# Transformer layer with attention, pooling, routed experts and a gated embedding

A Trainium2 kernel in raw Bass, and a series of changes to it. Each change is traced through the code, then its result is given.

The sync, scalar, pool, vector and tensor engines each run their own stream in one block, and semaphores order every hand-over between them. Most weights pass through `ring`, eight slots of 4096 floats per partition: the sync engine reloads a slot once `ring_free` or, in further passes, `more_free` shows that it was given back, and the tensor engine reads it once the slot's own count has risen. Three units of the first expert quad bypass the ring and go to `early_place`. The tensor engine forms projections, scores, attention and the mixed output in eight PSUM banks, which the scalar and vector engines copy out, and banks 0 to 3 carry the residual sum on into the expert part. The 32 experts are handled in quads of four, two quads per step, each with gather, gate, up, down and scatter, and further passes run only when an expert has more than 32 tokens.

## The inputs

The reference program's inputs, by name, type and shape:

~~~text
x: float32 [1, 256, 1024]
p: float32 [1, 1, 256, 256]
g_mix: float32 [1, 1024]
w_in: float32 [1, 1024, 2048]
w_pool: float32 [1, 4, 128, 128]
pool_scale: float32 [1, 512]
w_out: float32 [1, 1024, 1024]
rel_bias: float32 [32, 8]
g_ffn: float32 [1, 1024]
w_r1: float32 [1, 1024, 4]
b_r1: float32 [1, 4]
w_r2: float32 [1, 4, 1024, 8]
b_r2: float32 [1, 4, 8]
w_gate: float32 [1, 4, 8, 1024, 512]
w_up: float32 [1, 4, 8, 1024, 512]
w_down: float32 [1, 4, 8, 512, 1024]
g_ple: float32 [1, 1024]
w_ple_proj: float32 [1, 256, 1024]
w_ple_gate: float32 [1, 1024, 1024]
g_final: float32 [1024]
~~~

## The kernel

This version passes the check below. Parts that the changes do not touch are left out, as marked.

~~~python
from contextlib import ExitStack
import numpy as np
import concourse.bass as bass
from concourse import mybir
F32 = mybir.dt.float32
I32 = mybir.dt.int32
ALU = mybir.AluOpType
ACT = mybir.ActivationFunctionType
AX = mybir.AxisListType.X
P = 128
SEQ = 256
TILES = SEQ // P
D = 1024
HEADS, HEAD_DIM = 8, 64
D_ATTN = HEADS * HEAD_DIM
GROUPS, GROUP_EXPERTS, D_EXPERT = 4, 8, 512
EXPERTS = GROUPS * GROUP_EXPERTS
QUAD = 4
SLOTS = 32
QUADS_PER_STEP = 2
STEPS = EXPERTS // QUAD // QUADS_PER_STEP
PASSES = SEQ // SLOTS
D_PLE = 256
POOL_WINDOWS = (2, 4, 8, 16)
POOL_GROUPS = len(POOL_WINDOWS)
PAD = 16
BUCKETS, MAX_DIST = 32, 128
EPS = 1e-6
MASKED = -1e30
RING = 8
UNIT = 4096
W_IN_UNITS, W_OUT_UNITS, QUAD_UNITS = 4, 2, 12
EARLY = (4, 2, 6)
FIRST_EXPERT_UNIT = W_IN_UNITS + W_OUT_UNITS - len(EARLY)
STEP_UNITS = QUADS_PER_STEP * QUAD_UNITS
STEP_USES = STEP_UNITS // RING
EXPERT_UNITS = STEPS * STEP_UNITS
BIAS_ROW = 384
NO_SLOT = 1000.0
PIECES = ((0, 0, 512, 0), (0, 512, 1024, 1), (1, 0, 512, 2), (1, 512, 768, 3), (1, 768, 1024, 0))
PLE_BANKS = ((4, 5), (6, 4))
C_IDENT, C_FLIP, C_EARLIER, C_ONES, C_SLOT, C_FIRST, C_EDGE = 0, 128, 256, 384, 512, 544, 576
C_KEPT = C_EDGE + POOL_GROUPS * PAD
def layer_kernel(nc, a, out):
    with ExitStack() as ctx:
        def sbuf(name, cols, dt=F32, rows=P):
            return ctx.enter_context(nc.sbuf_tensor(name, [rows, cols], dt))
        def sem(name):
            return ctx.enter_context(nc.semaphore(name))
        ring = ctx.enter_context(nc.sbuf_tensor("ring", [P, RING, UNIT], F32))
        x_sb = ctx.enter_context(nc.sbuf_tensor("x_sb", [P, TILES, D], F32))
        h_sb = ctx.enter_context(nc.sbuf_tensor("h_sb", [P, TILES, D], F32))
        hT = ctx.enter_context(nc.sbuf_tensor("hT", [P, 8, SEQ], F32))
# ... lines 54 to 58 left out
        gains = ctx.enter_context(nc.sbuf_tensor("gains", [P, 3, 8], F32))
        g_final = sbuf("g_final_sb", D)
        consts = sbuf("consts", C_KEPT)
        w_pool = ctx.enter_context(nc.sbuf_tensor("w_pool_sb", [P, POOL_GROUPS, P], F32))
        pool_scale = sbuf("pool_scale_sb", POOL_GROUPS)
        router = ctx.enter_context(nc.sbuf_tensor("router", [P, 8, GROUPS + EXPERTS], F32))
# ... lines 65 to 72 left out
        row_max = ctx.enter_context(nc.sbuf_tensor("row_max", [P, HEADS, TILES], F32))
        neg_max = ctx.enter_context(nc.sbuf_tensor("neg_max", [P, HEADS, TILES], F32))
        row_sum = ctx.enter_context(nc.sbuf_tensor("row_sum", [P, TILES, HEADS], F32))
        row_inv = ctx.enter_context(nc.sbuf_tensor("row_inv", [P, TILES, HEADS], F32))
        routing = sbuf("routing", 12 * TILES * EXPERTS)
        tiny = ctx.enter_context(nc.sbuf_tensor("tiny", [P, 16, TILES], F32))
        ranks = ctx.enter_context(nc.sbuf_tensor("ranks", [P, TILES, EXPERTS], F32))
# ... lines 80 to 129 left out
        psum = ctx.enter_context(nc.psum_tensor("psum", [P, 8, 512], F32))
        bias_dram = nc.dram_tensor("bias_by_distance", [HEADS, BIAS_ROW], F32, kind="Internal").ap()
# ... lines 132 to 157 left out
        pT_ps, pT_sb, ple_ps, ple_sb = map(sem, ("pT_ps", "pT_sb", "ple_ps", "ple_sb"))
        open_ps, opened, final_x, gained, final_out, final_out_act = map(
            sem, ("gate_logits_ps", "gate_opened", "final_x", "gained", "final_out", "final_out_act"))
        names = ("selected", "sel_ready", "gath_ps", "xT_act", "xT_vec", "scat_ps", "scat_sb", "gate_ps", "silu_ready", "up_ps",
                 "hid_ready", "hidT_ps", "hidT_sb", "down_ps", "down_act", "down_vec", "scattered")
        early_in_0, early_in_1, early_in_2, early_in_3 = (sem(f"early_unit_in{i}") for i in range(4))
        x_added, copied_act = sem("x_added"), sem("copied_act")
        main_s = {n: sem("m_" + n) for n in names}
        more_s = {n: sem("o_" + n) for n in names}
        next_ranks = sem("next_ranks")
        w_in = a["w_in"][0].rearrange("(i p c) n -> i p (c n)", i=W_IN_UNITS, c=2)
        w_out = a["w_out"][0].rearrange("(i c p) n -> i p c n", i=W_OUT_UNITS, c=4)
        w_ple_gate = a["w_ple_gate"][0].rearrange("(j i p c) n -> j p i (c n)", j=2, i=2, c=2)
        w_ple = a["w_ple_proj"][0].rearrange("(c p) n -> p c n", p=P)
        w_gate, w_up = (a[n][0].rearrange("g (q e) (i p c) f -> (g q) i p e (c f)", e=QUAD, p=P, c=2)
                        for n in ("w_gate", "w_up"))
        w_down = a["w_down"][0].rearrange("g (q e) (i p) n -> (g q) i p e n", e=QUAD, p=P)
        x_dram = a["x"][0].rearrange("(t p) n -> t p n", p=P)
        out_dram = out[0].rearrange("(t p) n -> t p n", p=P)
        p_dram = a["p"][0, 0].rearrange("(t p) n -> p t n", p=P)
        def ring_position(u, first_quad):
            return FIRST_EXPERT_UNIT + u + (sum(early > u for early in EARLY) if first_quad else 0)
        def load_early(queue, which, experts, arrived):
            kind, part = divmod(EARLY[which], 4)
            for e in experts:
                places = early_place[which][e]
                n = 1024 // len(places)
                for i, place in enumerate(places):
                    queue.dma_start(place, (w_gate, w_up)[kind][0, part][:, e, n * i:n * i + n]).then_inc(arrived, 16)
        def broadcast(row):
            return row.rearrange("(o n) -> o n", o=1).broadcast_to([P, row.shape[0]])
        def unit(slot):
            return ring[:, slot, :]
        def expert_unit(slot):
            return unit(slot).rearrange("p (e n) -> p e n", e=QUAD)
        def squares(which, t):
            return 4 * which + 2 * t - (2 if which else 0)
        def sum_column(which, t, part):
            return 2 if part == 2 else 4 * which + 2 * t + part
        def half_of(v, t, half):
            return v[:, t, 512 * half:512 * half + 512]
        block = ctx.enter_context(nc.Block())
        @block.sync
        def _(sp):
# ... lines 202 to 204 left out
            with nc.allow_non_contiguous_dma(reason="512 pairs of values"):
                sp.dma_start(gains[:, 0, :].rearrange("p (i c) -> p i c", c=2),
                             a["g_mix"][0].rearrange("(i p c) -> p i c", i=4, c=2)).then_inc(gains_in, 16)
            sp.sem_inc(ring_free, RING)
            def load_w_in(i):
                sp.dma_start(unit(i), w_in[i]).then_inc(slot_in[i], 16)
            load_w_in(0)
            sp.dma_start(consts[:, P:], a["consts"][:, P:C_KEPT]).then_inc(consts_in, 16)
            sp.dma_start(v_area[0:BUCKETS, 0:SEQ], a["consts"][0:BUCKETS, C_KEPT:]).then_inc(early_in, 16)
            sp.dma_start(rel_bias[:, :], a["rel_bias"]).then_inc(early_in, 16)
            for i in range(1, W_IN_UNITS):
                load_w_in(i)
            sp.dma_start(w_pool[:, :, :], a["w_pool"][0].rearrange("g c d -> c g d")).then_inc(small_in, 16)
# ... lines 218 to 230 left out
            for i in range(W_OUT_UNITS):
                s = W_IN_UNITS + i
                sp.dma_start(unit(s).rearrange("p (c n) -> p c n", c=4), w_out[1 - i]).then_inc(slot_in[s], 16)
            def load_step(step, quad0, arrived, free, base, units=range(STEP_UNITS), first_quad=False):
                for u in units:
                    q, i = divmod(u, QUAD_UNITS)
                    kind, part = divmod(i, 4)
                    w = (w_gate, w_up, w_down)[kind]
                    position = ring_position(u, first_quad)
                    sp.wait_ge(free, step * STEP_UNITS + position - base + 1)
                    sp.dma_start(expert_unit(position % RING), w[bass.ds(quad0 + q, 1), part][0]
                                 ).then_inc(arrived[position % RING], 16)
            in_ring = [u for u in range(STEP_UNITS) if u not in EARLY]
            load_step(0, 0, slot_in, ring_free, 0, in_ring[:RING], True)
            sp.wait_ge(squared, squares(1, 1) + 2)
            load_early(sp, 1, (0,), early_in_1)
            sp.wait_ge(logitsT_ps, 1)
# ... lines 248 to 257 left out
            with sp.If(sp.value_load(most_int[0:1, 0:1], min_val=0, max_val=SEQ) > SLOTS):
                sp.wait_ge(ring_free, RING + FIRST_EXPERT_UNIT + EXPERT_UNITS)
                sp.sem_inc(more_free, RING)
                with sp.Fori(0, PASSES - 1) as again:
                    with sp.Fori(0, STEPS) as step:
                        load_step(again * STEPS + step, step * QUADS_PER_STEP, more_in, more_free, FIRST_EXPERT_UNIT)
                sp.wait_ge(more_free, RING + (PASSES - 1) * EXPERT_UNITS)
            for i in range(2):
                n = FIRST_EXPERT_UNIT + EXPERT_UNITS + i
                sp.wait_ge(ring_free, n + 1)
                sp.dma_start(unit(n % RING).rearrange("p (i n) -> p i n", i=2), w_ple_gate[i]
                             ).then_inc(slot_in[n % RING], 16)
            for t in range(TILES):
                for half in range(2):
                    sp.wait_ge(*((final_out_act, 1) if (t, half) == (1, 0) else (final_out, min(2 * t + half + 1, 3))))
                    sp.dma_start(out_dram[t][:, 512 * half:512 * half + 512], half_of(h_sb, t, half)
                                 ).then_inc(out_done, 16)
            sp.wait_ge(out_done, 16 * 2 * TILES)
        @block.scalar
        def _(act):
            warmed = [0]
            def load_table(func):
                i = warmed[0]
                warmed[0] += 1
                act.activation(warm[:, i:i + 1], eps[:, 0:1], func)
            def square(which, t, part, source, ready, at):
                act.wait_ge(ready, at)
                n = squares(which, t) + part
                if n:
                    act.wait_ge(squared, n)
                column = sum_column(which, t, part)
                act.activation(scratch[:, 0:source.shape[1]], source, ACT.Square,
                               accum_out=sum_sq[:, column:column + 1]).then_inc(squared, 1)
            def root_of(which, t):
                c = 2 * which + t
                if (which, t) == (0, 1):
                    act.wait_ge(squared_vec, 1)
                    part = eps[:, 0:1]
                else:
                    extra = int((which, t) == (3, 1))
                    act.wait_ge(squared, squares(which, t) + 2 + extra)
                    act.wait_ge(based, max(c, 1) + extra)
                    part = base[:, c:c + 1]
                column = sum_column(which, t, 2 if (which, t) == (3, 1) else 1)
                act.activation(root[:, c:c + 1], sum_sq[:, column:column + 1], ACT.Sqrt, scale=1.0 / D,
                               bias=part).then_inc(rooted, 1)
            def by_gain(which, dest, bank):
                for c in range(4):
                    last = act.activation(dest[:, c, :], psum[:, bank, P * c:P * c + P], ACT.Copy,
                                          scale=gains[:, which, c:c + 1])
                return last
            def turned_out(which, t, bank, dest):
                act.wait_ge(turned_ps, 4 * which + 2 * t + 1)
                by_gain(which, dest[:, 0:4, t * P:(t + 1) * P], bank).then_inc(turned_act, 1)
            act.wait_ge(vec, 1)
            load_table(ACT.Sqrt)
# ... lines 314 to 317 left out
            act.wait_ge(inverted, 2)
            act.activation(h_sb[:, 1, :], x_sb[:, 1, :], ACT.Copy, scale=rstd[:, 1:2]).then_inc(scaled[1], 1)
            act.wait_ge(gains_in, 16)
            for t in range(TILES):
# ... lines 322 to 331 left out
            def exponents(h):
                act.wait_ge(scored, h + 1)
                if h >= 2:
                    act.wait_ge(probs_ps, h - 1)
                for t in range(TILES):
                    lo, hi = (0, 128) if t == 0 else (128, 384)
                    act.activation(probs[h % 2][:, lo:hi], scores[h % 2][:, lo:hi], ACT.Exp,
                                   bias=neg_max[:, h, t:t + 1], accum_out=row_sum[:, t, h:h + 1]).then_inc(exped, 1)
            def head_pair_out(pair):
                act.wait_ge(attnT_ps, pair + 1)
                act.copy(mixT[:, pair, :], psum[:, 7, 256:512]).then_inc(attnT_sb, 1)
            exponents(0)
            exponents(1)
# ... lines 345 to 350 left out
                if h >= 2:
                    act.wait_ge(attn_ps, h - 1)
                act.copy(probsT[h % 2], psum[:, 6, 0:384]).then_inc(probs_sb, 1)
                if h % 2 == 0 and h >= 2:
                    head_pair_out(h // 2 - 1)
            load_table(ACT.Sqrt)
            act.wait_ge(attn_ps, HEADS)
            act.wait_ge(pT_ps, 1)
            act.copy(pT, psum[:, 6, :].rearrange("p (c t) -> p c t", c=2)).then_inc(pT_sb, 1)
            head_pair_out(HEADS // 2 - 1)
            def ple_out(t, half):
                act.wait_ge(ple_ps, 2 * t + half + 1)
                act.copy(ple[t][:, 512 * half:512 * half + 512], psum[:, PLE_BANKS[t][half], :]).then_inc(ple_sb, 1)
            act.wait_ge(later_gains_in, 32)
            for t in range(TILES):
                if t:
# ... lines 367 to 372 left out
            for t in range(TILES):
                act.wait_ge(turned_ps, 4 + 2 * t + 2)
                act.wait_ge(inverted, 2 + t + 1)
                act.activation(h_sb[:, t, :], h_sb[:, t, :], ACT.Copy, scale=rstd[:, 2 + t:3 + t]).then_inc(normed, 1)
            ple_out(0, 0)
            ple_out(0, 1)
# ... lines 379 to 385 left out
            def moe_step(step, s):
                for q in range(QUADS_PER_STEP):
                    n = step * QUADS_PER_STEP + q
                    act.wait_ge(s["gath_ps"], n * 2 + 1)
                    by_gain(1, xT[:, 0:4, :], 6).then_inc(s["xT_act"], 1)
                    act.wait_ge(s["gate_ps"], n + 1)
                    act.activation(silu, psum[:, 4, :], ACT.Silu).then_inc(s["silu_ready"], 1)
                    act.wait_ge(s["hidT_ps"], n + 1)
                    act.copy(hiddenT[:, :, :], psum[:, 4, :].rearrange("p (c s) -> p c s", c=4)
                             ).then_inc(s["hidT_sb"], 1)
                    act.wait_ge(s["down_ps"], n + 1)
                    act.copy(down_sb[:, 0:512], psum[:, 6, :]).then_inc(s["down_act"], 1)
# ... lines 398 to 417 left out
            for n, (t, lo, hi, bank) in enumerate(PIECES):
                act.wait_ge(open_ps, n + 1)
                act.wait_ge(inverted, 4 + t + 1)
                act.activation(h_sb[:, t, lo:hi], psum[:, bank, 0:hi - lo],
                               ACT.Sigmoid, scale=rstd[:, 4 + t:5 + t]).then_inc(opened, 1)
                if hi == D:
                    load_table(ACT.Sqrt)
# ... lines 425 to 434 left out
        def _(pool):
            pool.memset(pool_area[:, 0:3 * width].rearrange("p (g t) -> p g t", g=3 * POOL_GROUPS)[:, :, 0:PAD], 0.0
                        ).then_inc(padded, 1)
            pool.wait_ge(bias_row_ready, 2)
            pool.dma_start(bias_dram[:, :], bias_row).then_inc(bias_out, 16)
            pool.wait_ge(bias_out, 16)
# ... lines 441 to 476 left out
        def _(dve):
            steps = [0]
            def done(ins):
                steps[0] += 1
                ins.then_inc(vec, 1)
                dve.wait_ge(vec, steps[0])
# ... lines 483 to 485 left out
            def base_of(which, t):
                c = 2 * which + t
                dve.wait_ge(squared, squares(which, t) + 1)
                dve.tensor_scalar(base[:, c:c + 1], sum_sq[:, 2 * c:2 * c + 1], 1.0 / D, EPS, ALU.mult, ALU.add
                                  ).then_inc(based, 1)
            def invert(which, t):
                c = 2 * which + t
                dve.wait_ge(rooted, c + 1)
                dve.reciprocal(rstd[:, c:c + 1], root[:, c:c + 1]).then_inc(inverted, 1)
                dve.wait_ge(inverted, c + 1)
                return rstd[:, c:c + 1]
            def by_gain(which, dest, bank):
                return dve.tensor_tensor(dest, psum[:, bank, :].rearrange("p (c s) -> p c s", c=4),
                                         gains[:, which, 4:8].unsqueeze(2).broadcast_to([P, 4, P]), ALU.mult)
            def turned_out(which, t, bank, dest):
                dve.wait_ge(turned_ps, 4 * which + 2 * t + 2)
                by_gain(which, dest[:, 4:8, t * P:(t + 1) * P], bank).then_inc(turned_vec, 1)
# ... lines 503 to 523 left out
            def biased(h):
                dve.wait_ge(scores_ps, h + 1)
                if h >= 2:
                    dve.wait_ge(exped, 2 * (h - 1))
                for t in range(TILES):
                    lo, hi = (0, 128) if t == 0 else (128, 384)
                    done(dve.tensor_tensor_reduce(scores[h % 2][:, lo:hi], psum[:, 4 + h % 2, lo:hi],
                                                  bias_of[:, h, 256 - (hi - lo):256], 1.0, 3 * MASKED, ALU.add,
                                                  ALU.max, row_max[:, h, t:t + 1]))
                dve.tensor_scalar(neg_max[:, h, :], row_max[:, h, :], -1.0, None, ALU.mult).then_inc(scored, 1)
# ... lines 534 to 570 left out
            def row(i):
                return small[:, i, :, :]
            def spread(v, n):
                return v.unsqueeze(2).broadcast_to([P, TILES, n])
# ... lines 575 to 585 left out
            def one_hot(values, n, top, dest, scratch, inverse=False):
                done(dve.tensor_reduce(top, values, AX, ALU.max))
                done(dve.tensor_tensor(dest, values, spread(top, n), ALU.is_equal))
                done(dve.tensor_tensor(dest, dest, first[:, 0:n].unsqueeze(1).broadcast_to([P, TILES, n]), ALU.mult))
                done(dve.tensor_reduce(scratch, dest, AX, ALU.max))
                done(dve.tensor_tensor(dest, dest, spread(scratch, n), ALU.not_equal if inverse else ALU.is_equal))
# ... lines 592 to 628 left out
            def moe_step(step, quad0, s, moved_on=None, first_quad=False):
                if moved_on is not None:
                    dve.wait_ge(next_ranks, moved_on)
                for q in range(QUADS_PER_STEP):
                    n = step * QUADS_PER_STEP + q
                    e0 = (quad0 + q) * QUAD
                    def of_quad(v):
                        return v[:, :, bass.ds(e0, QUAD)].unsqueeze(3).broadcast_to([P, TILES, QUAD, SLOTS])
# ... lines 637 to 642 left out
                    dve.tensor_tensor(weighted, select, of_quad(gates), ALU.mult).then_inc(s["sel_ready"], 1)
                    dve.wait_ge(s["gath_ps"], n * 2 + 2)
                    by_gain(1, xT[:, 4:8, :], 7).then_inc(s["xT_vec"], 1)
                    dve.wait_ge(s["scat_ps"], n + 1)
# ... lines 647 to 675 left out
            for n, (t, lo, hi, _) in enumerate(PIECES):
# ... lines 677 to 685 left out
                elif hi < D:
                    dve.wait_ge(squared, squares(3, 1) + 2)
                    dve.wait_ge(based, 7)
                    column = sum_column(3, 1, 1)
                    dve.scalar_tensor_tensor(out=base[:, 7:8], in0=sum_sq[:, column:column + 1], scalar=1.0 / D,
                                             in1=base[:, 7:8], op0=ALU.mult, op1=ALU.add).then_inc(based, 1)
                else:
                    scale = invert(3, t)
# ... lines 694 to 698 left out
        def _(pe):
            def pairs(v, t, c):
                i, c2 = divmod(c, 2)
                return v[:, t, 256 * i + c2:256 * i + 256:2]
            def turn(which, t, source):
                for c in range(8):
                    if c % 4 == 0 and which == 1:
                        pe.wait_ge(summed, 2 * t + c // 4 + 1)
                    elif c % 4 == 0:
                        pe.wait_ge(*((summed, 4 + t + 1), (copied_act, t + 1))[c // 4])
                    last = pe.transpose(psum[:, 4 + 2 * t + c // 4, P * (c % 4):P * (c % 4) + P],
                                        pairs(source, t, c), ident)
                    if (which, t, c) == (1, 0, 0):
                        last.then_inc(ring_free, 1)
                    if c % 4 == 3:
                        last.then_inc(turned_ps, 1)
            def stay_warm(bank, n):
                for _ in range(n):
                    pe.matmul(psum[:, bank, 0:P], filler, filler, start=True, stop=True)
# ... lines 718 to 720 left out
            for t in range(TILES):
                pe.wait_ge(scaled[t], 1)
                for c in range(8):
                    last = pe.transpose(psum[:, 2 * t + c // 4, P * (c % 4):P * (c % 4) + P], pairs(h_sb, t, c), ident)
                    if c % 4 == 3:
                        last.then_inc(turned_ps, 1)
            pe.wait_ge(early_in, 32)
            pe.matmul(psum[0:HEADS, 7, 0:SEQ], rel_bias[:, :], bucket_of, start=True, stop=True).then_inc(bias_ps, 1)
            chunk_bank = {**{c: c // 2 for c in range(8)}, **{12 + g: 4 + g // 2 for g in range(4)}}
            order = [12, 13, 14, 15, 0, 1, 4, 5, 2, 3, 6, 7]
            w = [unit(i).rearrange("p (c n) -> p c n", c=2) for i in range(W_IN_UNITS)]
            def project(c, m):
                half = SEQ * (m % 2)
                return pe.matmul(psum[:, chunk_bank[m], half:half + SEQ], w[c // 2][:, c % 2, P * m:P * m + P],
                                 hT[:, c, :], start=(c == 0 and m % 2 == 0), stop=(c == 7), skip_group_check=True)
            def project_v(c, t):
                return pe.matmul(psum[:, 6 + t, :], hT[:, c, t * P:(t + 1) * P], w[c // 2][:, c % 2, 1024:1536],
                                 start=(c == 0), stop=(c == 7), skip_group_check=True)
            pe.wait_ge(turned_act, 2)
            pe.wait_ge(turned_vec, 2)
            for c in range(6):
                if c % 2 == 0:
                    pe.wait_ge(slot_in[c // 2], 16)
                for m in order:
                    project(c, m)
            pe.wait_ge(slot_in[3], 16)
            for i in range(0, 12, 2):
                for m in order[i:i + 2]:
                    for c in (6, 7):
                        last = project(c, m)
                last.then_inc(z_ps, 1)
            def score(h):
                r = HEAD_DIM * (h % 2)
                q_h, k_h = (v[r:r + HEAD_DIM, h // 2, :] for v in (qT, kT))
                if h >= 2:
                    pe.wait_ge(scored, h - 1)
                pe.matmul(psum[:, 4 + h % 2, 0:128], q_h[:, 0:P], k_h[:, 0:P], start=True, stop=True)
                pe.matmul(psum[:, 4 + h % 2, 128:384], q_h[:, P:], k_h, start=True, stop=True).then_inc(scores_ps, 1)
            def mix(c, t, first_one, last_one):
                w_c = unit(W_IN_UNITS + 1 - c // 4).rearrange("p (c n) -> p c n", c=4)[:, c % 4, :]
                for half in range(2):
                    last = pe.matmul(psum[:, 2 * t + half, :], mixT[:, c, t * P:(t + 1) * P],
                                     w_c[:, 512 * half:512 * half + 512], start=first_one, stop=last_one,
                                     skip_group_check=True)
                    if last_one:
                        last.then_inc(mix_ps, 1)
            def turn_probs(h):
                pe.wait_ge(exped, 2 * (h + 1))
                if h >= 1:
                    pe.wait_ge(probs_sb, h)
                for i in range(3):
                    last = pe.transpose(psum[:, 6, P * i:P * i + P], probs[h % 2][:, P * i:P * i + P], ident)
                    if h + i == 0:
                        last.then_inc(ring_free, 1)
                last.then_inc(probs_ps, 1)
            def turn_pair(pair):
                pe.wait_ge(attn_sb, pair + 1)
                for t in range(TILES):
                    last = pe.transpose(psum[:, 7, 256 + P * t:256 + P * t + P],
                                        h_sb[:, t, pair * P:(pair + 1) * P], flip)
                last.then_inc(attnT_ps, 1)
            def attend(h):
                pe.wait_ge(probs_sb, h + 1)
                if h % 2 == 0 and h >= 2:
                    pe.wait_ge(attnT_sb, h // 2)
                o = psum[:, 7, 0:256].rearrange("p (t h d) -> p t h d", t=TILES, h=2)
                values = v_sb[:, :, h * HEAD_DIM:(h + 1) * HEAD_DIM]
                head_first = pe.matmul(o[:, 0, h % 2, :], probsT[h % 2][:, 0:P], values[:, 0, :], start=True, stop=True)
                if h == POOL_GROUPS - 1:
                    head_first.then_inc(ring_free, 1)
                pe.matmul(o[:, 1, h % 2, :], probsT[h % 2][:, P:2 * P], values[:, 0, :], start=True, stop=False)
                pe.matmul(o[:, 1, h % 2, :], probsT[h % 2][:, 2 * P:], values[:, 1, :], start=False, stop=True
                          ).then_inc(attn_ps, 1)
            pe.wait_ge(z_vec, 2)
            pe.wait_ge(z_act, 4)
            score(0)
            score(1)
            for c in range(8):
                for t in range(TILES):
                    last = project_v(c, t)
                    if t == 0 and c % 2 == 0 and c > 0:
                        last.then_inc(ring_free, 1)
                    if c == 7:
                        last.then_inc(z_ps, 1)
            pe.wait_ge(small_in, 32)
            for g in range(POOL_GROUPS):
                pe.wait_ge(pooled, g + 1)
                pe.matmul(psum[:, g // 2, 256 * (g % 2):256 * (g % 2) + 256], w_pool[:, g, :],
                          (sum_a, sum_b)[g % 2][:, g, PAD:], start=True, stop=True).then_inc(pool_ps, 1)
            pe.wait_ge(slot_in[4], 16)
            pe.wait_ge(consts_in, 16)
            pe.wait_ge(z_vec, 3)
            for h in range(HEADS):
                turn_probs(h)
                if h % 2 == 0 and h >= 2:
                    turn_pair(h // 2 - 1)
                if h + 2 < HEADS:
                    score(h + 2)
                if h == 0:
                    pe.wait_ge(z_act, 5)
                    pe.wait_ge(pool_done, POOL_GROUPS)
                if h < 4:
                    for t in range(TILES):
                        mix(4 + h, t, h == 0, False)
                elif h in (4, 5):
                    pe.wait_ge(slot_in[5], 16)
                    pe.wait_ge(attnT_sb, h - 3)
                    for t in range(TILES):
                        mix(h - 4, t, False, False)
                elif h == 7:
                    mix(2, 0, False, False)
                attend(h)
            mix(2, 1, False, False)
            pe.wait_ge(p_in, 16)
            pe.wait_ge(probs_sb, HEADS)
            for c in range(2):
                for t in range(TILES):
                    last = pe.transpose(psum[:, 6, SEQ * c + P * t:SEQ * c + P * t + P],
                                        p_sb[:, t, c * P:(c + 1) * P], ident)
            last.then_inc(pT_ps, 1)
            turn_pair(3)
            pe.wait_ge(attnT_sb, 4)
            for t in range(TILES):
                mix(3, t, False, True)
            for t in range(TILES):
                if t:
                    pe.wait_ge(pT_sb, 1)
                    pe.wait_ge(attnT_sb, 4)
                turn(1, t, h_sb)
            def embed(t, half, c):
                last = pe.matmul(psum[:, PLE_BANKS[t][half], :], pT[:, c, t * P:(t + 1) * P],
                                 w_ple_sb[:, c, 512 * half:512 * half + 512], start=(c == 0), stop=(c == 1))
                if c == 1:
                    last.then_inc(ple_ps, 1)
            pe.wait_ge(w_ple_in, 16)
            pe.wait_ge(turned_act, 3)
            embed(0, 0, 0)
            embed(0, 0, 1)
            pe.wait_ge(router_ready, 1 + GROUPS)
            pe.wait_ge(turned_act, 4)
            pe.wait_ge(turned_vec, 4)
            for c in range(8):
                last = pe.matmul(psum[0:GROUPS + EXPERTS, 6, 0:SEQ], router[:, c, :], hT[:, c, :],
# ... lines 864 to 876 left out
            embed(1, 1, 1)
            def add_x(t, half):
                pe.matmul(psum[:, 2 * t + half, :], ident, half_of(x_sb, t, half), start=False, stop=False,
                          skip_group_check=True).then_inc(x_added, 1)
            add_x(0, 0)
            add_x(0, 1)
# ... lines 883 to 887 left out
            pe.matmul(psum[:, 7, 64:96], ones, taken[:, 0, :], start=True, stop=False)
            pe.matmul(psum[:, 7, 64:96], ones, taken[:, 1, :], start=False, stop=True).then_inc(rank_ps, 1)
            add_x(1, 0)
            pe.wait_ge(ple_sb, 2 * TILES)
            def moe_step(step, s, arrived, free, base, first_quad=False):
                def unit_in(u):
                    if first_quad and u in EARLY:
                        which = EARLY.index(u)
                        for arrived_early, n_parts in (((early_in_0, 4),), ((early_in_1, 4),),
                                                       ((early_in_2, 3), (early_in_3, 2)))[which]:
                            pe.wait_ge(arrived_early, 16 * n_parts)
                        return [[v[:, lo:lo + 512] for v in places for lo in range(0, v.shape[1], 512)]
                                for places in early_place[which]]
                    position = ring_position(u, first_quad)
                    pe.wait_ge(arrived[position % RING],
                               step * (16 * STEP_USES) + 16 * ((position - base) // RING + 1))
                    return [[expert_unit(position % RING)[:, e, lo:lo + 512] for lo in (0, 512)]
                            for e in range(QUAD)]
                def strips(bank, lhsT, w_u, part, start, stop, used_before):
                    for e in range(QUAD):
                        last = pe.matmul(psum[SLOTS * e:SLOTS * e + SLOTS, bank, :],
                                         lhsT[:, SLOTS * e:SLOTS * e + SLOTS], w_u[e][part],
                                         start=start, stop=stop, skip_group_check=True)
                        if used_before and e == 0:
                            last.then_inc(free, 1)
                    return last
                def gather(half, first_unit_used=False):
                    for c in range(4 * half, 4 * half + 4):
                        for t in range(TILES):
                            last = pe.matmul(psum[:, 6 + half, P * (c % 4):P * (c % 4) + P], pairs(h_sb, t, c),
                                             select[:, t, :, :], start=(t == 0), stop=(t == 1))
                            if first_unit_used and c % 4 + t == 0:
                                last.then_inc(free, 1)
                    return last
                for q in range(QUADS_PER_STEP):
                    n = step * QUADS_PER_STEP + q
                    pe.wait_ge(s["selected"], n + 1)
                    gather(0).then_inc(s["gath_ps"], 1)
                    if first_quad and q == 0:
                        add_x(1, 1)
                    pe.wait_ge(s["xT_act"], n + 1)
                    for kind, name in enumerate(("gate_ps", "up_ps")):
                        for i in range(4):
                            if (kind, i) == (0, 1):
                                gather(1, first_unit_used=True).then_inc(s["gath_ps"], 1)
                            if (kind, i) == (0, 2):
                                pe.wait_ge(s["sel_ready"], n + 1)
                                for t in range(TILES):
                                    last = pe.matmul(psum[:, 5, P * t:P * t + P], weighted[:, t, :, :], ident,
                                                     start=True, stop=True)
                                last.then_inc(s["scat_ps"], 1)
                                pe.wait_ge(s["xT_vec"], n + 1)
                            if (kind, i) == (1, 0):
                                pe.wait_ge(s["scat_sb"], n + 1)
                            u = q * QUAD_UNITS + 4 * kind + i
                            w_u = unit_in(u)
                            gives_back = 4 * kind + i > 1 and not (first_quad and u - 1 in EARLY)
                            for c2 in range(2):
                                last = strips(4 + kind, xT[:, 2 * i + c2, :], w_u, c2, i + c2 == 0,
                                              i == 3 and c2 == 1, gives_back and c2 == 0)
                        last.then_inc(s[name], 1)
                    pe.wait_ge(s["hid_ready"], n + 1)
                    for c in range(4):
                        last = pe.transpose(psum[:, 4, P * c:P * c + P], hidden[:, P * c:P * c + P], ident)
                        if c == 0:
                            last.then_inc(free, 1)
                    last.then_inc(s["hidT_ps"], 1)
                    pe.wait_ge(s["hidT_sb"], n + 1)
                    for i in range(4):
                        if i:
                            stay_warm(5, 8)
                        w_u = unit_in(q * QUAD_UNITS + 8 + i)
                        for half in range(2):
                            last = strips(6 + half, hiddenT[:, i, :], w_u, half, i == 0, i == 3,
                                          half == 0 and i > 0)
                    last.then_inc(s["down_ps"], 1)
                    pe.wait_ge(s["down_act"], n + 1)
                    pe.wait_ge(s["down_vec"], n + 1)
                    for t in range(TILES):
                        for half in range(2):
# ... lines 968 to 970 left out
                            if t + half == 0:
                                last.then_inc(free, 1)
                        last.then_inc(s["scattered"], 1)
            pe.wait_ge(normed, 2)
# ... lines 975 to 980 left out
                    with pe.Fori(0, STEPS) as step:
                        moe_step(again * STEPS + step, more_s, more_in, more_free, FIRST_EXPERT_UNIT)
                pe.nop()
            for t in range(TILES):
                turn(2, t, x_sb)
            w_g = []
            gate_positions = range(FIRST_EXPERT_UNIT + EXPERT_UNITS, FIRST_EXPERT_UNIT + EXPERT_UNITS + 2)
            for n in gate_positions:
                w_g.append(unit(n % RING).rearrange("p (c n) -> p c n", c=4))
            for n, (t, lo, hi, bank) in enumerate(PIECES):
                if n >= 4:
                    pe.wait_ge(opened, n - 3)
                pe.wait_ge(turned_act, 5 + t)
                pe.wait_ge(turned_vec, 5 + t)
                for c in range(8):
                    if n == 0 and c % 4 == 0:
                        at = gate_positions[c // 4]
                        pe.wait_ge(slot_in[at % RING], 16 * (at // RING + 1))
                    last = pe.matmul(psum[:, bank, 0:hi - lo],
                                     gateT[:, c, t * P:(t + 1) * P], w_g[c // 4][:, c % 4, lo:hi],
                                     start=(c == 0), stop=(c == 7))
                last.then_inc(open_ps, 1)
def constant_table():
    import math
# ... lines 1005 to 1020 left out
INPUTS = ["x", "p", "g_mix", "w_in", "w_pool", "pool_scale", "w_out", "rel_bias", "g_ffn", "w_r1", "b_r1", "w_r2",
          "b_r2", "w_gate", "w_up", "w_down", "g_ple", "w_ple_proj", "w_ple_gate", "g_final"]
def kernel(**inputs):
# ... lines 1024 to 1027 left out
    for name in [*INPUTS, "consts"]:
        array = constant_table() if name == "consts" else np.ascontiguousarray(inputs[name])
        arrays[f"in_{name}"] = array
        aps[name] = nc.dram_tensor(f"in_{name}", array.shape, mybir.dt.from_np(array.dtype), kind="ExternalInput").ap()
    out = nc.dram_tensor("out_x", (1, SEQ, D), F32, kind="ExternalOutput").ap()
# ... lines 1033 to 1036 left out
~~~

## The check

Each version is built for the chip and then run in the instruction-level simulator with its race detector on. The run must end, and the outputs must be finite and agree with the reference within bounds. A version can fail by a data race (a PSUM bank conflict among them), a semaphore race, a deadlock, NaN or inf, wrong values, a read of memory that it has not written, or a refusal by the build. The simulator fills memory that was never written with NaN and refuses most reads of bytes that still belong to an earlier tile.

## Change 1, to the kernel above

This one passes the check and is taken as given; a later change starts from it.

~~~diff
--- before.py
+++ after.py
@@ -30,7 +30,7 @@
 RING = 8
 UNIT = 4096
 W_IN_UNITS, W_OUT_UNITS, QUAD_UNITS = 4, 2, 12
-EARLY = (4, 2, 6)
+EARLY = (2, 3, 4)
 FIRST_EXPERT_UNIT = W_IN_UNITS + W_OUT_UNITS - len(EARLY)
 STEP_UNITS = QUADS_PER_STEP * QUAD_UNITS
 STEP_USES = STEP_UNITS // RING
@@ -176,7 +176,7 @@
         out_dram = out[0].rearrange("(t p) n -> t p n", p=P)
         p_dram = a["p"][0, 0].rearrange("(t p) n -> p t n", p=P)
         def ring_position(u, first_quad):
-            return FIRST_EXPERT_UNIT + u + (sum(early > u for early in EARLY) if first_quad else 0)
+            return FIRST_EXPERT_UNIT + u + (len(EARLY) if first_quad and u < EARLY[0] else 0)
         def load_early(queue, which, experts, arrived):
             kind, part = divmod(EARLY[which], 4)
             for e in experts:
@@ -911,25 +911,20 @@
                         if used_before and e == 0:
                             last.then_inc(free, 1)
                     return last
-                def gather(half, first_unit_used=False):
-                    for c in range(4 * half, 4 * half + 4):
-                        for t in range(TILES):
-                            last = pe.matmul(psum[:, 6 + half, P * (c % 4):P * (c % 4) + P], pairs(h_sb, t, c),
-                                             select[:, t, :, :], start=(t == 0), stop=(t == 1))
-                            if first_unit_used and c % 4 + t == 0:
-                                last.then_inc(free, 1)
-                    return last
                 for q in range(QUADS_PER_STEP):
                     n = step * QUADS_PER_STEP + q
                     pe.wait_ge(s["selected"], n + 1)
-                    gather(0).then_inc(s["gath_ps"], 1)
+                    for c in range(8):
+                        for t in range(TILES):
+                            last = pe.matmul(psum[:, 6 + c // 4, P * (c % 4):P * (c % 4) + P], pairs(h_sb, t, c),
+                                             select[:, t, :, :], start=(t == 0), stop=(t == 1))
+                        if c % 4 == 3:
+                            last.then_inc(s["gath_ps"], 1)
                     if first_quad and q == 0:
                         add_x(1, 1)
                     pe.wait_ge(s["xT_act"], n + 1)
                     for kind, name in enumerate(("gate_ps", "up_ps")):
                         for i in range(4):
-                            if (kind, i) == (0, 1):
-                                gather(1, first_unit_used=True).then_inc(s["gath_ps"], 1)
                             if (kind, i) == (0, 2):
                                 pe.wait_ge(s["sel_ready"], n + 1)
                                 for t in range(TILES):
@@ -941,10 +936,9 @@
                                 pe.wait_ge(s["scat_sb"], n + 1)
                             u = q * QUAD_UNITS + 4 * kind + i
                             w_u = unit_in(u)
-                            gives_back = 4 * kind + i > 1 and not (first_quad and u - 1 in EARLY)
                             for c2 in range(2):
                                 last = strips(4 + kind, xT[:, 2 * i + c2, :], w_u, c2, i + c2 == 0,
-                                              i == 3 and c2 == 1, gives_back and c2 == 0)
+                                              i == 3 and c2 == 1, c2 == 0 and (kind, i) != (0, 0) and not (first_quad and u - 1 in EARLY))
                         last.then_inc(s[name], 1)
                     pe.wait_ge(s["hid_ready"], n + 1)
                     for c in range(4):
@@ -955,7 +949,7 @@
                     pe.wait_ge(s["hidT_sb"], n + 1)
                     for i in range(4):
                         if i:
-                            stay_warm(5, 8)
+                            stay_warm(5, 5)
                         w_u = unit_in(q * QUAD_UNITS + 8 + i)
                         for half in range(2):
                             last = strips(6 + half, hiddenT[:, i, :], w_u, half, i == 0, i == 3,
@@ -984,8 +978,8 @@
             for t in range(TILES):
                 turn(2, t, x_sb)
             w_g = []
-            gate_positions = range(FIRST_EXPERT_UNIT + EXPERT_UNITS, FIRST_EXPERT_UNIT + EXPERT_UNITS + 2)
-            for n in gate_positions:
+            for n in range(FIRST_EXPERT_UNIT + EXPERT_UNITS, FIRST_EXPERT_UNIT + EXPERT_UNITS + 2):
+                pe.wait_ge(slot_in[n % RING], 16 * (n // RING + 1))
                 w_g.append(unit(n % RING).rearrange("p (c n) -> p c n", c=4))
             for n, (t, lo, hi, bank) in enumerate(PIECES):
                 if n >= 4:
@@ -993,9 +987,6 @@
                 pe.wait_ge(turned_act, 5 + t)
                 pe.wait_ge(turned_vec, 5 + t)
                 for c in range(8):
-                    if n == 0 and c % 4 == 0:
-                        at = gate_positions[c // 4]
-                        pe.wait_ge(slot_in[at % RING], 16 * (at // RING + 1))
                     last = pe.matmul(psum[:, bank, 0:hi - lo],
                                      gateT[:, c, t * P:(t + 1) * P], w_g[c // 4][:, c % 4, lo:hi],
                                      start=(c == 0), stop=(c == 7))
~~~

## Change 2, to the kernel above

This one passes the check and is taken as given; a later change starts from it.

~~~diff
--- before.py
+++ after.py
@@ -37,8 +37,10 @@
 EXPERT_UNITS = STEPS * STEP_UNITS
 BIAS_ROW = 384
 NO_SLOT = 1000.0
+MIX_BETWEEN = (((4, 0), (4, 1)), ((5, 0), (5, 1)), ((6, 0),), ((6, 1),), ((7, 0),), ((7, 1),),
+               ((0, 0), (0, 1)), ((1, 0), (1, 1)))
 PIECES = ((0, 0, 512, 0), (0, 512, 1024, 1), (1, 0, 512, 2), (1, 512, 768, 3), (1, 768, 1024, 0))
-PLE_BANKS = ((4, 5), (6, 4))
+PLE_BANKS = ((5, 4), (6, 5))
 C_IDENT, C_FLIP, C_EARLIER, C_ONES, C_SLOT, C_FIRST, C_EDGE = 0, 128, 256, 384, 512, 544, 576
 C_KEPT = C_EDGE + POOL_GROUPS * PAD
 def layer_kernel(nc, a, out):
@@ -161,6 +163,7 @@
         names = ("selected", "sel_ready", "gath_ps", "xT_act", "xT_vec", "scat_ps", "scat_sb", "gate_ps", "silu_ready", "up_ps",
                  "hid_ready", "hidT_ps", "hidT_sb", "down_ps", "down_act", "down_vec", "scattered")
         early_in_0, early_in_1, early_in_2, early_in_3 = (sem(f"early_unit_in{i}") for i in range(4))
+        w_in_first = sem("w_in_first_half")
         x_added, copied_act = sem("x_added"), sem("copied_act")
         main_s = {n: sem("m_" + n) for n in names}
         more_s = {n: sem("o_" + n) for n in names}
@@ -208,7 +211,8 @@
             sp.sem_inc(ring_free, RING)
             def load_w_in(i):
                 sp.dma_start(unit(i), w_in[i]).then_inc(slot_in[i], 16)
-            load_w_in(0)
+            sp.dma_start(unit(0)[:, 0:2048], w_in[0][:, 0:2048]).then_inc(w_in_first, 16)
+            sp.dma_start(unit(0)[:, 2048:], w_in[0][:, 2048:]).then_inc(slot_in[0], 16)
             sp.dma_start(consts[:, P:], a["consts"][:, P:C_KEPT]).then_inc(consts_in, 16)
             sp.dma_start(v_area[0:BUCKETS, 0:SEQ], a["consts"][0:BUCKETS, C_KEPT:]).then_inc(early_in, 16)
             sp.dma_start(rel_bias[:, :], a["rel_bias"]).then_inc(early_in, 16)
@@ -354,10 +358,10 @@
                 if h % 2 == 0 and h >= 2:
                     head_pair_out(h // 2 - 1)
             load_table(ACT.Sqrt)
+            head_pair_out(HEADS // 2 - 1)
             act.wait_ge(attn_ps, HEADS)
             act.wait_ge(pT_ps, 1)
             act.copy(pT, psum[:, 6, :].rearrange("p (c t) -> p c t", c=2)).then_inc(pT_sb, 1)
-            head_pair_out(HEADS // 2 - 1)
             def ple_out(t, half):
                 act.wait_ge(ple_ps, 2 * t + half + 1)
                 act.copy(ple[t][:, 512 * half:512 * half + 512], psum[:, PLE_BANKS[t][half], :]).then_inc(ple_sb, 1)
@@ -724,8 +728,6 @@
                     last = pe.transpose(psum[:, 2 * t + c // 4, P * (c % 4):P * (c % 4) + P], pairs(h_sb, t, c), ident)
                     if c % 4 == 3:
                         last.then_inc(turned_ps, 1)
-            pe.wait_ge(early_in, 32)
-            pe.matmul(psum[0:HEADS, 7, 0:SEQ], rel_bias[:, :], bucket_of, start=True, stop=True).then_inc(bias_ps, 1)
             chunk_bank = {**{c: c // 2 for c in range(8)}, **{12 + g: 4 + g // 2 for g in range(4)}}
             order = [12, 13, 14, 15, 0, 1, 4, 5, 2, 3, 6, 7]
             w = [unit(i).rearrange("p (c n) -> p c n", c=2) for i in range(W_IN_UNITS)]
@@ -738,11 +740,16 @@
                                  start=(c == 0), stop=(c == 7), skip_group_check=True)
             pe.wait_ge(turned_act, 2)
             pe.wait_ge(turned_vec, 2)
+            pe.wait_ge(w_in_first, 16)
             for c in range(6):
-                if c % 2 == 0:
+                if c > 0 and c % 2 == 0 or c == 1:
                     pe.wait_ge(slot_in[c // 2], 16)
                 for m in order:
                     project(c, m)
+                if c == 0:
+                    pe.wait_ge(early_in, 32)
+                    pe.matmul(psum[0:HEADS, 7, 0:SEQ], rel_bias[:, :], bucket_of, start=True, stop=True
+                              ).then_inc(bias_ps, 1)
             pe.wait_ge(slot_in[3], 16)
             for i in range(0, 12, 2):
                 for m in order[i:i + 2]:
@@ -786,16 +793,19 @@
                 o = psum[:, 7, 0:256].rearrange("p (t h d) -> p t h d", t=TILES, h=2)
                 values = v_sb[:, :, h * HEAD_DIM:(h + 1) * HEAD_DIM]
                 head_first = pe.matmul(o[:, 0, h % 2, :], probsT[h % 2][:, 0:P], values[:, 0, :], start=True, stop=True)
-                if h == POOL_GROUPS - 1:
+                if h == 5:
                     head_first.then_inc(ring_free, 1)
                 pe.matmul(o[:, 1, h % 2, :], probsT[h % 2][:, P:2 * P], values[:, 0, :], start=True, stop=False)
                 pe.matmul(o[:, 1, h % 2, :], probsT[h % 2][:, 2 * P:], values[:, 1, :], start=False, stop=True
                           ).then_inc(attn_ps, 1)
+            pe.wait_ge(bias_row_ready, 2)
+            for t in range(TILES):
+                project_v(0, t)
             pe.wait_ge(z_vec, 2)
             pe.wait_ge(z_act, 4)
             score(0)
             score(1)
-            for c in range(8):
+            for c in range(1, 8):
                 for t in range(TILES):
                     last = project_v(c, t)
                     if t == 0 and c % 2 == 0 and c > 0:
@@ -819,17 +829,15 @@
                 if h == 0:
                     pe.wait_ge(z_act, 5)
                     pe.wait_ge(pool_done, POOL_GROUPS)
-                if h < 4:
-                    for t in range(TILES):
-                        mix(4 + h, t, h == 0, False)
-                elif h in (4, 5):
-                    pe.wait_ge(slot_in[5], 16)
-                    pe.wait_ge(attnT_sb, h - 3)
-                    for t in range(TILES):
-                        mix(h - 4, t, False, False)
-                elif h == 7:
-                    mix(2, 0, False, False)
+                for c, t in MIX_BETWEEN[h]:
+                    if c < 4:
+                        pe.wait_ge(slot_in[5], 16)
+                        pe.wait_ge(attnT_sb, c + 1)
+                    mix(c, t, (c, h) == (4, 0), False)
                 attend(h)
+            pe.wait_ge(attnT_sb, 3)
+            mix(2, 0, False, False)
+            turn_pair(3)
             mix(2, 1, False, False)
             pe.wait_ge(p_in, 16)
             pe.wait_ge(probs_sb, HEADS)
@@ -838,7 +846,6 @@
                     last = pe.transpose(psum[:, 6, SEQ * c + P * t:SEQ * c + P * t + P],
                                         p_sb[:, t, c * P:(c + 1) * P], ident)
             last.then_inc(pT_ps, 1)
-            turn_pair(3)
             pe.wait_ge(attnT_sb, 4)
             for t in range(TILES):
                 mix(3, t, False, True)
@@ -853,7 +860,7 @@
                 if c == 1:
                     last.then_inc(ple_ps, 1)
             pe.wait_ge(w_ple_in, 16)
-            pe.wait_ge(turned_act, 3)
+            pe.wait_ge(turned_vec, 3)
             embed(0, 0, 0)
             embed(0, 0, 1)
             pe.wait_ge(router_ready, 1 + GROUPS)
~~~

## Change 3, on top of change 2

~~~diff
--- before.py
+++ after.py
@@ -358,10 +358,10 @@
                 if h % 2 == 0 and h >= 2:
                     head_pair_out(h // 2 - 1)
             load_table(ACT.Sqrt)
-            head_pair_out(HEADS // 2 - 1)
             act.wait_ge(attn_ps, HEADS)
             act.wait_ge(pT_ps, 1)
             act.copy(pT, psum[:, 6, :].rearrange("p (c t) -> p c t", c=2)).then_inc(pT_sb, 1)
+            head_pair_out(HEADS // 2 - 1)
             def ple_out(t, half):
                 act.wait_ge(ple_ps, 2 * t + half + 1)
                 act.copy(ple[t][:, 512 * half:512 * half + 512], psum[:, PLE_BANKS[t][half], :]).then_inc(ple_sb, 1)
@@ -728,6 +728,8 @@
                     last = pe.transpose(psum[:, 2 * t + c // 4, P * (c % 4):P * (c % 4) + P], pairs(h_sb, t, c), ident)
                     if c % 4 == 3:
                         last.then_inc(turned_ps, 1)
+            pe.wait_ge(early_in, 32)
+            pe.matmul(psum[0:HEADS, 7, 0:SEQ], rel_bias[:, :], bucket_of, start=True, stop=True).then_inc(bias_ps, 1)
             chunk_bank = {**{c: c // 2 for c in range(8)}, **{12 + g: 4 + g // 2 for g in range(4)}}
             order = [12, 13, 14, 15, 0, 1, 4, 5, 2, 3, 6, 7]
             w = [unit(i).rearrange("p (c n) -> p c n", c=2) for i in range(W_IN_UNITS)]
@@ -746,10 +748,6 @@
                     pe.wait_ge(slot_in[c // 2], 16)
                 for m in order:
                     project(c, m)
-                if c == 0:
-                    pe.wait_ge(early_in, 32)
-                    pe.matmul(psum[0:HEADS, 7, 0:SEQ], rel_bias[:, :], bucket_of, start=True, stop=True
-                              ).then_inc(bias_ps, 1)
             pe.wait_ge(slot_in[3], 16)
             for i in range(0, 12, 2):
                 for m in order[i:i + 2]:
~~~

The change puts the bias matmul back ahead of the projections and moves the last `head_pair_out` after the `pT` copy. Two things are to be checked: whether the waits on `pT_ps`, `attnT_ps` and `attnT_sb` form no cycle between the scalar and tensor engines, and whether the bias row in bank 7 stays intact from its matmul until its readers have raised `bias_row_ready` to 2.

After its head loop the tensor engine waits for `attnT_sb` at 3, which `head_pair_out(2)` supplies inside the scalar engine's head loop. It then runs `turn_pair(3)`, raising `attnT_ps` to 4, and the transposes of `p_sb`, raising `pT_ps` to 1. Only then does it wait for `attnT_sb` at 4. Its waits for `p_in` and for `probs_sb` at 8 ahead of those transposes are met in the kernel printed at the top, which has the same scalar order. `turn_pair(3)` needs `attn_sb` at 4; in the version it starts from, the scalar engine stands at `attnT_ps` there, so nothing behind `load_table(ACT.Sqrt)` feeds that count. The scalar engine now waits for `attn_ps` at 8, `pT_ps` at 1 and `attnT_ps` at 4. All three are raised before the tensor engine needs `attnT_sb` at 4, so no circle closes.

The bias matmul writes partitions 0 to 7 of bank 7. It needs `early_in` at 32, which two loads of 16 give. `project` writes only the banks in `chunk_bank`, 0 to 5. The next bank 7 write is `project_v(0, 1)`, behind `pe.wait_ge(bias_row_ready, 2)`, so the row stays intact for its readers.

Verdict: it passes the check.

Result: the version passed the check.

## Change 4, on top of change 1

~~~diff
--- before.py
+++ after.py
@@ -920,8 +920,8 @@
                                              select[:, t, :, :], start=(t == 0), stop=(t == 1))
                         if c % 4 == 3:
                             last.then_inc(s["gath_ps"], 1)
-                    if first_quad and q == 0:
-                        add_x(1, 1)
+                        if first_quad and (q, c) == (0, 3):
+                            add_x(1, 1)
                     pe.wait_ge(s["xT_act"], n + 1)
                     for kind, name in enumerate(("gate_ps", "up_ps")):
                         for i in range(4):
~~~

The change issues `add_x(1, 1)` between the fourth and fifth gather chunks of the first quad instead of after all eight. Two things are to be checked: whether bank 3 has no pending reader and still holds its open accumulation when `add_x(1, 1)` adds to it, and whether the `gath_ps` and `x_added` increments keep the counts and meanings their waiters assume.

`add_x(1, 1)` writes `psum[:, 2 * t + half, :]`, which is bank 3, with `start=False`. The gather chunks write banks 6 and 7. In the version it starts from, all eight chunks and the add stand between the wait on `s["selected"]` and the wait on `s["xT_act"]`, with no `wait_ge` among them. Moving the add inside that run leaves what the tensor engine has waited for unchanged, so every earlier reader of bank 3 is ordered before it exactly as it was. The chunks use `start=(t == 0)`, and the Trainium skill's PSUM page says that such a matmul clears written bits only in its own bank. Bank 3 therefore keeps its open sum, and the add accumulates.

At `c == 3` the `gath_ps` increment is attached to `last` before the add is issued, and `add_x` has its own matmul. `gath_ps` still rises by two per quad, for banks 6 and 7. `(q, c) == (0, 3)` occurs once per call, so `x_added` still gets its fourth increment from `(1, 1)`, after `(0, 0)`, `(0, 1)` and `(1, 0)`.

Verdict: it passes the check.

Result: the version passed the check.

## Change 5, on top of change 3

~~~diff
--- before.py
+++ after.py
@@ -791,19 +791,16 @@
                 o = psum[:, 7, 0:256].rearrange("p (t h d) -> p t h d", t=TILES, h=2)
                 values = v_sb[:, :, h * HEAD_DIM:(h + 1) * HEAD_DIM]
                 head_first = pe.matmul(o[:, 0, h % 2, :], probsT[h % 2][:, 0:P], values[:, 0, :], start=True, stop=True)
-                if h == 5:
+                if h == POOL_GROUPS - 1:
                     head_first.then_inc(ring_free, 1)
                 pe.matmul(o[:, 1, h % 2, :], probsT[h % 2][:, P:2 * P], values[:, 0, :], start=True, stop=False)
                 pe.matmul(o[:, 1, h % 2, :], probsT[h % 2][:, 2 * P:], values[:, 1, :], start=False, stop=True
                           ).then_inc(attn_ps, 1)
-            pe.wait_ge(bias_row_ready, 2)
-            for t in range(TILES):
-                project_v(0, t)
             pe.wait_ge(z_vec, 2)
             pe.wait_ge(z_act, 4)
             score(0)
             score(1)
-            for c in range(1, 8):
+            for c in range(8):
                 for t in range(TILES):
                     last = project_v(c, t)
                     if t == 0 and c % 2 == 0 and c > 0:
~~~

The change folds chunk 0 of `project_v` back into the main loop, drops its `bias_row_ready` wait, and moves one `ring_free` increment in `attend` from head 5 to head `POOL_GROUPS - 1`. Two things are to be checked: whether the `z_vec` and `z_act` waits order the bias row's readers before `project_v(0, 1)` writes bank 7, and whether every `mix` read of ring slot 4 precedes the increment that releases it.

Chunk 0 now follows `pe.wait_ge(z_vec, 2)`, `pe.wait_ge(z_act, 4)` and the two scores, the same tensor-engine sequence that the kernel printed at the top has in front of its first `project_v`. What decides lies at the second place.

`ring_free` starts at 8. The `project_v` loop adds one at chunks 2, 4 and 6, `turn_probs(0)` adds one, and `attend(3)`, since `POOL_GROUPS - 1` is 3, now adds the fifth: 13. In `load_step`, unit 9 of the first quad has position 3 + 9 = 12, slot 4, and waits for `ring_free` at 13. Its load of `w_down` into slot 4 may therefore start once the first matmul of `attend(3)` is done.

Slot 4 still holds the `w_out` half that `mix` reads for chunks 4 to 7 through `unit(W_IN_UNITS + 1 - c // 4)`. `MIX_BETWEEN` puts `(7, 0)` at head 4 and `(7, 1)` at head 5, both after that release. The tensor engine has waited only for `slot_in[4]` at 16, the first load. `mix(7, 0, False, False)` reads the slot with nothing ordering it against the second load, so it can multiply by expert weights.

Verdict: it fails with a data race.

Result: the version failed with a data race.

~~~text
RaceCondition: Single-core race (core 0)
READ(ring) without proper synchronization with prior op WRITE(ring) that updates slot_in4 to 32, but this READ only waited on slot_in4 >= 16. The prior op is SDMA packets on HWDGE queue of SP (qSPDynamicHW) engines 0,1,2,3,4,5,6,7,8,9,10,11,12,13,14,15 (#31 on engine 0).
Prior Instruction I-92 :  SP DMACopy wait:S[ring_free]>=13 out=[dt.float32@ring_set+16384:[[32768, 128], [1024, 4], [1, 1024]]] in=[dt.float32@in_w_down_set+131072:[[1024, 128], [524288, 4], [1, 1024]]] queue=qSPDynamicHW mode=Copy oob_is_err=True cce_op=AluOpType.bypass single_packet=False ant_dge_precooked=True  update:S[slot_in4]+=16
[cut]
~~~
